# A change to a kernel

A Trainium2 kernel in raw Bass. Each change is traced through the code before it is run; then its result is given, and at the end why.

## The inputs

From the reference program:

~~~python
D_MODEL = 1024
BATCH = 1
SEQ = 1024
DEPTH = 1
N_META = 16
HG_HEADS = 8
HG_DK = 128
HG_DV = D_MODEL // HG_HEADS
HG_KWIDTH = HG_HEADS * HG_DK
HG_VWIDTH = HG_HEADS * HG_DV
CHUNK = 64
SUB = 16
POOL_WINDOWS = (2, 4, 8, 16)
POOL_GROUPS = len(POOL_WINDOWS)
POOL_WIDTH = D_MODEL
POOL_GDIM = POOL_WIDTH // POOL_GROUPS
EPS = 1e-6
IN_SIZES = (HG_KWIDTH, HG_KWIDTH, HG_VWIDTH, HG_VWIDTH, POOL_WIDTH, POOL_WIDTH, D_MODEL, D_MODEL)
IN_COLS = sum(IN_SIZES)
kernel_name = 'hybrid_hgrn2_pool_block'
_drawn_inputs = setup_inputs
def setup_inputs(seed: int = 0) -> dict:
    key = jax.random.key(seed)
    ks = jax.random.split(key, 13)
    nrm = jax.random.normal
    d = D_MODEL
    f32 = jnp.float32
    return {
        'x': nrm(ks[0], (BATCH, SEQ, d), f32),
        'meta_tokens': nrm(ks[1], (N_META, d), f32),
        'norm_w': 1.0 + 0.02 * nrm(ks[2], (DEPTH, d), f32),
        'w_in': nrm(ks[3], (DEPTH, d, IN_COLS), f32) * d ** -0.5,
        'b_in': 0.01 * nrm(ks[4], (DEPTH, IN_COLS), f32),
        'lb_logits': 0.1 * nrm(ks[5], (DEPTH + 1, HG_KWIDTH), f32),
        'hg_norm_w': 1.0 + 0.02 * nrm(ks[6], (DEPTH, HG_VWIDTH), f32),
        'pool_w': nrm(ks[7], (DEPTH, POOL_GROUPS, POOL_GDIM, POOL_GDIM), f32) * POOL_GDIM ** -0.5,
        'pool_scale': 1.0 + 0.02 * nrm(ks[8], (DEPTH, POOL_WIDTH), f32),
        'w_down_hg': nrm(ks[9], (DEPTH, HG_VWIDTH, d), f32) * HG_VWIDTH ** -0.5,
        'w_down_pool': nrm(ks[10], (DEPTH, POOL_WIDTH, d), f32) * POOL_WIDTH ** -0.5,
        'w_out': nrm(ks[11], (DEPTH, d, d), f32) * d ** -0.5,
        'final_norm_w': 1.0 + 0.02 * nrm(ks[12], (d,), f32),
    }
def setup_inputs(seed=0):
    import zlib
    import numpy as np
    out = dict(_drawn_inputs(seed))
    spreads = {}
    factors = {'meta_tokens': 4.583,
     'norm_w': 3.662,
     'b_in': 6.119,
     'hg_norm_w': 8.0,
     'pool_scale': 8.0,
     'final_norm_w': 2.89}
    for name, (base, spread) in spreads.items():
        noise = np.random.default_rng([zlib.crc32(name.encode()), seed]).standard_normal(out[name].shape)
        drawn = base * np.exp(spread * noise) if base else spread * noise
        out[name] = jnp.asarray(drawn.astype(out[name].dtype))
    for name, factor in factors.items():
        out[name] = (out[name] * factor).astype(out[name].dtype)
    return out
~~~

## The kernel

This version passes the check below. Parts that the changes do not touch are left out, as marked.

~~~python
from contextlib import ExitStack
import concourse.bass as bass
from concourse import mybir
ALU = mybir.AluOpType
ACT = mybir.ActivationFunctionType
AX = mybir.AxisListType
F32 = mybir.dt.float32
F32R = mybir.dt.float32r
U8 = mybir.dt.uint8
P = 128
D = 1024
NK = D // P
# ... lines 13 to 16 left out
CHUNKS = SEQ // P
LEVELS = 7
STEPS = 6
HALF = 512
# ... lines 21 to 25 left out
S1, S2, S3, S4 = range(4)
SUM_OF = {2: S2, 3: S1, 4: S3, 5: S4}
R_B11, R_B21, R_V6, R_V5, R_V7, R_B22, R_V4 = range(7)
SUM_MADE = {S1: 1, S3: 2, S2: 3, S4: 4}
EARLY = 2
EARLY_SUMS = [(p, s) for p in range(EARLY) for s in (S1, S2, S4)]
RING = 4
# ... lines 33 to 46 left out
PAIRS = pair_table()
N_PAIRS = len(PAIRS)
P_POOL, P_MM, P_MH, P_DH, P_DP = 18, 26, 28, 32, 36
LAST = N_PAIRS - 1
OUT = N_PAIRS
OUT_PAIRS = range(OUT, OUT + 4)
FINAL = OUT + 3
LATE = (OUT, OUT + 1)
# ... lines 55 to 58 left out
ORDER += [(p, i) for i in (0, 1, 5, 3, 2, 4, 6) for p in LATE]
ORDER += [(OUT + 2, i) for i in range(PRODUCTS)]
ORDER += [(FINAL, i) for i in (0, 1, 2, 3, 5, 4, 6)]
POS = {key: n for n, key in enumerate(ORDER)}
N_PROD = len(ORDER)
ADD_ORDER = [(0, 11), (0, 22), (1, 11), (0, 12), (1, 22), (1, 12)]
ADD_ORDER += [(p, c) for p in range(2, N_PAIRS) for c in (11, 22, 12)]
ADD_ORDER += [(p, c) for c in (11, 12, 22) for p in LATE]
ADD_ORDER += [(OUT + 2, 11), (OUT + 2, 22), (OUT + 2, 12), (FINAL, 11), (FINAL, 12), (FINAL, 22)]
ADDED = {key: n + 1 for n, key in enumerate(ADD_ORDER)}
COPY_ORDER = [(p, c) for c in (1, 5, 2) for p in range(EARLY)]
COPY_ORDER += [(p, c) for p in range(2, N_PAIRS) for c in (1, 2, 5)]
COPY_ORDER += [(p, c) for c in (1, 5, 2) for p in LATE]
COPY_ORDER += [(p, c) for p in (OUT + 2, FINAL) for c in (1, 2, 5)]
COPIED = {key: n + 1 for n, key in enumerate(COPY_ORDER)}
META_PAIRS = [p for p in range(N_PAIRS) if PAIRS[p][0] in ("FV", "U")]
META_AT = {p: n for n, p in enumerate(META_PAIRS)}
META_IN = {p: 1 if p >= 18 else 0 for p in META_PAIRS}
QUARTERS = ((0, 0), (1, 1), (0, 1), (1, 0))
SPILLED = [(p, x) for p in range(N_PAIRS) for x in range(4) if PAIRS[p][1 + QUARTERS[x][0]][0] in (MP, MH)]
# ... lines 79 to 81 left out
SQUARES = [(p, n, t) for n, t in ((0, 0), (0, 1), (1, 1), (1, 0)) for p in LATE]
SQUARES += [(OUT + 2, n, t) for n, t in QUARTERS]
SQUARES += [(FINAL, 0, 0), (FINAL, 0, 1), (FINAL, 1, 1), (FINAL, 1, 0)]
SQUARED = {key: n + 1 for n, key in enumerate(SQUARES)}
ROWS = [(p, n) for n in range(2) for p in LATE] + [(p, n) for p in (OUT + 2, FINAL) for n in range(2)]
# ... lines 87 to 115 left out
def hybrid_block(nc, x, meta, norm_w, wstream, pool_w, b_in, lb_logits, hg_norm_w, pool_scale, final_norm_w, out):
    names = ExitStack()
    with names:
        sem_names = [
# ... lines 120 to 133 left out
            "out_b12_loaded", "out_b12_negated", "out_v5_added", "out_v7_added", "out_loaded0", "out_loaded1", "out_loaded2", "out_loaded3", "out_loaded4", "out_loaded5",
            "out_loaded6", "out_sum_made",
            "g_loaded0", "g_loaded1", "part_made", "part_stored0", "part_stored1", "part_stored2", "part_stored3",
            "sp_loaded0", "sp_loaded1", "sp_loaded2", "m_made",
            "fnw_loaded", "xr_loaded", "z_done", "z_squared",
            "res_added00", "res_added01", "res_added10", "res_added11", "res_added20", "res_added21", "res_added30",
            "res_added31", "z_mean", "z_rstd", "z_left_mean", "z_root",
            "z_weighted", "row_left_done", "row_right_done", "left_stored0", "left_stored1", "right_stored0",
            "right_stored1",
        ]
        S = {n: names.enter_context(nc.semaphore(n)) for n in sem_names}
        tokens = x
        here = [16512]
        def at(name, shape, dtype, offset=None):
            size = 4 if dtype != U8 else 1
            for n in shape[1:]:
                size *= n
            if offset is None:
                offset = here[0]
                here[0] += (size + 31) // 32 * 32
            assert offset + size <= 229368, (name, offset + size)
            return nc.alloc_sbuf_tensor_at(name, shape, dtype, offset=offset)
# ... lines 156 to 161 left out
        o_ms = at("o_ms", [P, CHUNKS], F32)
        o_rs = at("o_rs", [P, CHUNKS], F32)
        minus_half = at("minus_half", [P, 16], F32)
        ident = at("ident", [P, P], F32)
# ... lines 166 to 176 left out
        raws = at("raws", [P, RAWS, D], F32)
# ... lines 178 to 213 left out
        xsq = at("xsq", [P, D], F32, scratch - 8192)
        xin = [at(f"xin{n}", [P, D], F32, (scratch, scratch + 4096, scratch + 8192, fg_at, scratch - 4096)[n])
               for n in range(5)]
        raw_early = at("raw_early", [P, D], F32, vt_at)
        b12_whole = at("b12_whole", [P, KH, HALF], F32, R_AT + R_V7 * 16384)
        sums_early = [at(f"sum_early{n}", [P, HALF], F32, scratch + 4160 + 2048 * n) for n in range(4)]
        nw = at("nw", [P, D], F32, scratch + 12288)
        hrow = at("hrow", [P, 2, D], F32, scratch + 16384)
# ... lines 222 to 245 left out
        side = work + 5 * 8192
        zu = [at(f"zu{n}", [P, HALF], F32, work + 1536 + 2048 * n) for n in range(4)]
        zq = [at(f"zq{n}", [P, HALF], F32, side + 2048 * n) for n in range(4)]
        gate_in = [at(f"gate_in{n}", [P, HALF], F32, side + 8192 + 2048 * n) for n in range(2)]
        sp_in = [at(f"sp_in{n}", [P, HALF], F32, side - 8192 + 2048 * n) for n in range(3)]
        pt_in = [at(f"pt_in{n}", [P, HALF], F32, side + (-2048, 8192, 10240)[n]) for n in range(3)]
        mm = at("mm", [P, NK, SEQ], F32, work)
        m = [mm[:, n, :] for n in range(NK)]
        b12_out = at("b12_out", [P, KH, HALF], F32, side)
        out_sums = [at(f"out_sum{n}", [P, HALF], F32, ring_at + RING * 4096 + 2048 * n) for n in range(4)]
# ... lines 256 to 268 stand in the diff
                (FINAL, 0, 0): right_of(6), (FINAL, 0, 1): right_of(7),
                (FINAL, 1, 1): behind(0), (FINAL, 1, 0): behind(1)}
        z = {key: at(f"z{key[0]}{key[1]}{key[2]}", [P, HALF], F32, place) for key, place in z_at.items()}
        xr_at = {(1, 0): behind(2), (1, 1): behind(3), (0, 0): behind(4), (0, 1): behind(5)}
# ... lines 273 to 275 left out
        z_rs = at("z_rs", [P, CHUNKS], F32, work + 53248 + 96)
        z_left = at("z_left", [P, CHUNKS], F32, work + 53248 + 128)
        z_root = at("z_root", [P, CHUNKS], F32, work + 53248 + 160)
        z_part = at("z_part", [P, CHUNKS], F32, work + 53248 + 192)
        acc = [names.enter_context(nc.psum_tensor(f"acc{n}", [P, HALF], F32)) for n in range(4)]
        levels = names.enter_context(nc.psum_tensor("levels", [P, 2, HALF], F32))
# ... lines 282 to 287 stand in the diff
        a_dram = nc.dram_tensor("a_spill", [NK, 2, P, HALF], F32, kind="Internal").ap()
        c_dram = nc.dram_tensor("c_spill", [NK, 2, P, HALF], F32, kind="Internal").ap()
        gate_dram = {MP: nc.dram_tensor("smp_spill", [NK, 2, P, HALF], F32, kind="Internal").ap(),
# ... lines 291 to 304 left out
        left_stored = (S["left_stored0"], S["left_stored1"])
        right_stored = (S["right_stored0"], S["right_stored1"])
# ... lines 307 to 323 left out
        def sum_made(p, s):
            if p >= OUT:
                return sums_before(p) + (S3, S1, S2, S4).index(s) + 1
# ... lines 327 to 338 left out
        def bank_of(p, i):
            if p == 1 and i in (3, 5):
                return lev
            if p in (OUT + 1, FINAL) and i in (1, 3, 5):
                return misc[0] if i == 1 else lev
            return acc[p % 2] if i in (0, 2, 4, 6) else acc[2] if i == 1 else acc[3]
        def quarter(p, n, t):
# ... lines 346 to 348 left out
            s, sm = slice(t * HALF, (t + 1) * HALF), slice(META + t * HALF, META + (t + 1) * HALF)
# ... lines 350 to 368 left out
        def turned(p, n):
            bank = misc[0] if p == 0 else acc[(p + 1) % 2]
# ... lines 371 to 373 left out
        def bias_of(p, n):
            if p >= OUT:
                return None
            mat, blk = PAIRS[p][1 + n]
            return None if isinstance(mat, str) else bias[:, blk, mat:mat + 1]
# ... lines 379 to 425 left out
        def _(sp):
            def load_raw(b):
                if b >= RAWS:
                    p, n = divmod(b - RAWS, 2)
                    sp.wait_ge(S["sums_made"], sums_before(max(p + 1, EARLY)))
                    sp.wait_ge(S["w_lo"], POS[p, 6 if n else 1] + 1)
                    if p in META_AT:
                        sp.wait_ge(S["meta_mm"], META_AT[p] + 1)
                sp.dma_start(raw[b % RAWS][:, :], wstream[b]).then_inc(raw_loaded[b % RAWS], 16)
            def load_x(i):
                if i >= 5:
                    sp.wait_ge(S["h_row"], 5 if i == 8 else i - 4)
                sp.dma_start(xin[xin_slot(i)][:, :], tokens[(i - 1) * P:i * P, :]).then_inc(x_loaded[xin_slot(i)], 16)
            sp.dma_start(xin[0][0:META, :], meta[:, :]).then_inc(x_loaded[0], 16)
# ... lines 440 to 449 left out
            sp.dma_start(raw_early[:, :], wstream[3]).then_inc(S["early_loaded"], 16)
            load_x(8)
            def begin_third(p):
                if p:
                    sp.wait_ge(S["h_row"], 8)
                sp.dma_start((sums_early if p else sums)[S3][:, :], wstream[2 * p + 1][:, 0:HALF]) \
# ... lines 456 to 458 left out
            def load_gate(u):
                n, t = QUARTERS[u % 4]
                after(sp, S["part_made"], u - 1)
                sp.wait_ge(spill_stored[u % 4], 16 * STORES_OF[P_MH + u // 4, u % 4])
                sp.dma_start(gate_in[u % 2][:, :], gate_dram[MH][2 * (u // 4) + n, t]).then_inc(g_loaded[u % 2], 16)
            def load_merge(u):
                n, t = QUARTERS[u % 4]
                if u == 0:
                    sp.wait_ge(S["r_lo"], 7 + R_V5 + 1)
                elif u == 1:
                    sp.wait_ge(S["part_made"], 16)
                sp.wait_ge(part_stored[u % 4], 16 * (u // 4 + 1))
                after(sp, S["m_made"], u - 2)
                blk = 2 * (u // 4) + n
                sp.dma_start(sp_in[u % 3][:, :], gate_dram[MP][blk, t]).then_inc(sp_loaded[u % 3], 16)
                sp.dma_start(pt_in[u % 3][:, :], part_dram[blk, t]).then_inc(sp_loaded[u % 3], 16)
            def out_operand(dst, h, n):
                b = 2 * N_PAIRS + 4 * n + 2 * h
                return sp.dma_start(dst.rearrange("p (b k) c -> p b (k c)", b=2), wstream[b:b + 2].rearrange("b p c -> p b c"))
            def load_slot(slot):
                h, n = ((0, 0), (1, 0), (1, 1), (0, 0), (1, 1), (1, 1), (1, 0))[slot]
                sp.wait_ge(S["mm_done"], POS[LAST, slot] + 1)
                out_operand(r_lo_f[slot][:, :, :], h, n).then_inc(out_loaded[slot], 16)
            for b in range(3, 2 * N_PAIRS):
# ... lines 483 to 487 left out
                if n == 1 and P_DH <= p:
                    for u in range(1 if gate_first else 0, 4):
                        if p < P_DP:
                            load_gate(4 * (p - P_DH) + u)
                        else:
                            load_merge(4 * (p - P_DP) + u)
                if n == 1 and p == P_DP + 1:
                    for x in range(4):
                        sp.wait_ge(part_stored[x], 64)
                    out_operand(b12_out[:, :, :], 0, 1).then_inc(S["out_b12_loaded"], 16)
            load_merge(12)
            load_merge(13)
# ... lines 500 to 509 stand in the diff
                    for k in range(2):
                        sp.wait_ge(left_stored[k], 32)
                        sp.wait_ge(right_stored[k], 32)
                    for r, c in ((0, 0), (0, 1), (1, 1), (1, 0)):
                        rows = out_block(FINAL, r)
                        sp.dma_start(xr[r, c][:, :], tokens[rows * P:(rows + 1) * P, c * HALF:(c + 1) * HALF]) \
# ... lines 516 to 522 stand in the diff
        @block.gpsimd
        def _(pool):
            steps = Steps(pool, S["pool_step"])
            steps.mark(pool.memset(ident[:, :], 0.0))
# ... lines 527 to 533 left out
            pool.affine_select(out=ident[:, :], in_=ident[:, :], compare_op=ALU.not_equal, fill=1.0, base=0,
# ... lines 535 to 555 left out
            def spread_masks():
# ... lines 557 to 559 left out
                for g in range(GROUPS):
                    rows = slice(g * GROUP, (g + 1) * GROUP)
# ... lines 562 to 564 left out
            def make_third(p):
                pool.wait_ge(third_begun[p], 16)
                pool.dma_start((sums_early if p else sums)[S3][:, :], wstream[2 * p][:, 0:HALF], accum_op=ALU.add) \
# ... lines 568 to 601 left out
            def o_rstd(r):
                pool.wait_ge(S["o_mean"], r + 1)
                pool.tensor_tensor(o_rs[:, :], o_ms[:, :], minus_half[:, 0:CHUNKS], ALU.pow).then_inc(S["o_rstd"], 1)
# ... lines 605 to 609 left out
            def store_spill(p, x):
                n, t = QUARTERS[x]
                mat, blk = PAIRS[p][1 + n]
# ... lines 613 to 617 left out
                pool.dma_start(gate_dram[mat][blk, t], quarter(p, n, t)).then_inc(spill_stored[x], 16)
# ... lines 619 to 655 left out
            def z_rstd(n):
                pool.wait_ge(S["z_mean"], n + 1)
                pool.tensor_tensor(z_rs[:, n:n + 1], z_ms[:, n:n + 1], minus_half[:, 0:1], ALU.pow) \
                    .then_inc(S["z_rstd"], 1)
            def add_negated(slot, added):
                pool.wait_ge(out_loaded[slot], 16)
                pool.wait_ge(S["out_b12_negated"], 1)
                pool.dma_start(r_lo_f[slot][:, :, :], b12_out[:, :, :], accum_op=ALU.add).then_inc(added, 16)
            add_negated(3, S["out_v5_added"])
            add_negated(5, S["out_v7_added"])
            residual(OUT, 0, 0)
            residual(OUT + 1, 0, 0)
            pool.wait_ge(S["out_v5_added"], 16)
            pool.wait_ge(S["out_v7_added"], 16)
            pool.dma_start(fnw[:, :], final_norm_w[0:1, :].to_broadcast([P, D])).then_inc(S["fnw_loaded"], 16)
# ... lines 671 to 678 stand in the diff
            z_rstd(2)
            z_rstd(3)
            for n, t in QUARTERS:
                residual(OUT + 2, n, t)
            z_rstd(4)
            z_rstd(5)
        @block.scalar
        def _(act):
            steps = Steps(act, S["act_step"])
            act.dma_start(nw[:, :], norm_w[0:1, :].to_broadcast([P, D])).then_inc(S["norm_row_loaded"], 16)
            act.dma_start(logits[:, :, :], lb_logits[:, :, :]).then_inc(S["logits_loaded"], 16)
            def high(o):
                p, i = ORDER[o]
                if i in SUM_OF:
                    if p < EARLY and i == 4:
                        act.wait_ge(third_made[p], 16)
                    else:
                        act.wait_ge(S["sums_made"], sum_made(p, SUM_OF[i]))
                elif p >= OUT:
                    act.wait_ge(S["m_made"], m_count(p, 0 if i == 0 else 1))
                else:
                    n = 1 if i == 6 else 0
                    act.wait_ge(raw_loaded[(2 * p + n) % RAWS], raw_count(p, n))
                after(act, S["mm_done"], o - RING + 1)
                act.activation(high_of(o), operand(o), ACT.Copy).then_inc(S["w_hi"], 1)
# ... lines 704 to 717 left out
            def first_tile(i):
                act.wait_ge(S["h_tr"], i + 1)
                lower, upper = banks_of(i, P)
                c = slice((i - 1) * P, i * P)
# ... lines 722 to 724 left out
            def second_tile(i):
                act.wait_ge(S["h_tr"], i + 1)
                lower, upper = banks_of(i, P)
                c = slice((i - 5) * P, (i - 4) * P)
# ... lines 729 to 731 left out
            def v6_high(n):
                c = slice(n * 2 * P, (n + 1) * 2 * P)
                act.wait_ge(S["v6_made"], n + 1)
                act.activation(r_hi[R_V6][:, :, c], v6_whole[:, :, c], ACT.Copy).then_inc(S["v6_hi"], 1)
            def v5_high(n):
                c = slice(n * 2 * P, (n + 1) * 2 * P)
                act.wait_ge(S["v5_made"], 2 * n + 2)
                act.activation(r_hi[R_V5][:, :, c], r_lo_f[R_V6][:, :, c], ACT.Copy).then_inc(S["v5_hi"], 1)
            def v7_high(n):
                c = slice(n * 2 * P, (n + 1) * 2 * P)
                act.wait_ge(S["v7_made"], n + 1)
                act.activation(r_hi[R_V7][:, :, c], r_lo_f[R_V7][:, :, c], ACT.Copy).then_inc(S["v7_hi"], 1)
            def v4_high(n):
                c = slice(n * 2 * P, (n + 1) * 2 * P)
# ... lines 746 to 764 left out
            def copy_late_fifth(p):
                act.wait_ge(S["mm_done"], POS[p, 5] + 1)
                leave(fifth_of(p)[:, :], bank_of(p, 5)[:, :], None).then_inc(S["copied"], 1)
# ... lines 768 to 775 left out
            def last_quarter(p):
# ... lines 777 to 823 left out
                else:
                    if p == OUT:
                        act.wait_ge(S["m_made"], 16)
# ... lines 827 to 864 left out
            def during(p, i):
                if i == 0:
                    extra(p - 1, 2)
                    last_quarter(p - 1)
                elif i == 1:
                    copy_first(p)
                    if p in META_AT and META_IN[p] == 0:
                        meta_copy(p)
                elif i == 2 and p in META_AT and META_IN[p] == 1:
                    meta_copy(p)
                elif i == 3:
                    copy_second(p)
                    extra(p, 0)
                elif i == 4:
                    copy_fifth(p)
                elif i == 5 and p in META_AT:
                    meta_place(p, 0)
                elif i == 6:
                    extra(p, 1)
                    if p in META_AT:
                        meta_place(p, 1)
                if POS[p, i] + 3 < N_PROD:
                    high(POS[p, i] + 3)
# ... lines 888 to 907 left out
            def gates(j):
                one = slice(j, j + 1)
# ... lines 910 to 1014 left out
            for j in range(1, HEADS + 1):
                p, q, r = fv(j), qg(j), j - 1
                if r:
                    prepare_even(r)
                    prepare_odd(r)
                    for i in range(4):
                        during(p, i)
                during(p, 4)
                copy_v(r)
                during(p, 5)
                during(p, 6)
                for i in range(5):
                    during(q, i)
# ... lines 1028 to 1033 left out
                during(q, 5)
                gate_sigmoid(r, q)
                during(q, 6)
# ... lines 1037 to 1050 left out
            for p in range(P_POOL, P_MH):
                for i in range(PRODUCTS):
                    during(p, i)
# ... lines 1054 to 1073 left out
            for p in range(P_MH, LAST):
                for i in range(PRODUCTS):
                    during(p, i)
# ... lines 1077 to 1087 left out
            def out_operand_high(slot):
                if slot < 3:
                    act.wait_ge(out_loaded[slot], 16)
                elif slot in (3, 5):
                    act.wait_ge(S["out_v5_added"] if slot == 3 else S["out_v7_added"], 16)
                else:
                    act.wait_ge(S["out_sum_made"], 1 if slot == 4 else 2)
                act.activation(r_hi[slot][:, :, :], r_lo_f[slot][:, :, :], ACT.Copy).then_inc(S["r_hi"], 1)
            def square_z(p, n, t):
                v, x = SQUARED[p, n, t], QUARTERS.index((n, t))
                if p == FINAL:
                    act.wait_ge(S["z_done"], v - SQUARED[FINAL, 0, 0] + 1)
# ... lines 1100 to 1108 stand in the diff
            def row_left(n):
                p, blk = ROWS[n]
# ... lines 1111 to 1121 stand in the diff
                act.wait_ge(S["z_squared"], max(SQUARED[p, blk, 0], SQUARED[p, blk, 1]))
                act.wait_ge(S["z_left_mean"], n - ROOT_FROM + 1)
# ... lines 1124 to 1179 stand in the diff
            copy_second(p)
            high(POS[p, 6])
            row_left(2)
            row_left(3)
            copy_fifth(p)
# ... lines 1185 to 1201 stand in the diff
            square_z(FINAL, 0, 0)
            copy_fifth(FINAL)
            square_z(FINAL, 0, 1)
            root_z(6)
            row_left(6)
            square_z(FINAL, 1, 1)
            square_z(FINAL, 1, 0)
            root_z(7)
            row_left(7)
        @block.tensor
        def _(pe):
# ... lines 1213 to 1268 left out
            def half(p, i, part):
                slot, bank = POS[p, i] % RING, bank_of(p, i)
                if part == 0:
# ... lines 1272 to 1281 left out
                    elif i == 3 and (p < EARLY or p in LATE):
# ... lines 1283 to 1295 left out
                    elif i == 5 and p == OUT:
                        pe.wait_ge(S["added"], ADDED[LAST, 12])
# ... lines 1298 to 1342 left out
            def v_transposes(r):
# ... lines 1344 to 1351 left out
                pe.transpose(small[0:META, VM], vt[:, 0:META], ident[:, :]).then_inc(S["v_tr"], 1)
# ... lines 1353 to 1380 left out
            def k_transposes(r):
# ... lines 1382 to 1385 left out
                pe.transpose(small[0:META, KM], kt[:, 0:META], ident[:, :]).then_inc(S["k_tr"], 1)
# ... lines 1387 to 1482 left out
        def _(dve):
# ... lines 1484 to 1509 left out
            def b21_low(i):
                c = slice((i - 1) * P, i * P)
# ... lines 1512 to 1515 left out
            def piece(i):
                return slice((i - 5) * P, (i - 4) * P)
# ... lines 1518 to 1521 left out
            def two(n):
                return slice(n * 2 * P, (n + 1) * 2 * P)
# ... lines 1524 to 1559 left out
            def low(o):
                dve.wait_ge(S["w_hi"], o + 1)
                dve.tensor_tensor(low_of(o), operand(o), high_of(o).bitcast(F32), ALU.subtract).then_inc(S["w_lo"], 1)
            def early_sum(p, s):
                a11, a12 = raw_half(p, 0, 0), raw_half(p, 0, 1)
                a21, a22 = (raw_early[:, 0:HALF], raw_early[:, HALF:D]) if p else (raw_half(0, 1, 0), raw_half(0, 1, 1))
                made, done = (sums_early if p else sums), S["sums_made"]
                if s == S1:
# ... lines 1568 to 1574 left out
                elif s == S2:
                    dve.wait_ge(done, sum_made(p, S1))
                    a, b = made[S1][:, :], a11
                else:
                    dve.wait_ge(done, sum_made(p, S2))
                    a, b = made[S2][:, :], a12
                dve.tensor_tensor(made[s][:, :], a, b, ALU.add).then_inc(done, 1)
            def weight_sums(p):
# ... lines 1583 to 1587 left out
                dve.tensor_tensor(sums[S1][:, :], a21, a22, ALU.add).then_inc(done, 1)
                dve.tensor_tensor(sums[S3][:, :], a11, a21, ALU.add).then_inc(done, 1)
                dve.wait_ge(done, sum_made(p, S1))
                dve.tensor_tensor(sums[S2][:, :], sums[S1][:, :], a11, ALU.add).then_inc(done, 1)
                dve.wait_ge(done, sum_made(p, S2))
                dve.tensor_tensor(sums[S4][:, :], sums[S2][:, :], a12, ALU.add).then_inc(done, 1)
            def quarter_free(p, x):
                kind, g = kind_of(p), (p - P_POOL) // 2
                n, t = QUARTERS[x]
                if p == FINAL and x == 1:
                    dve.wait_ge(left_stored[0], 32)
                elif p == 0:
                    dve.wait_ge(S["sums_made"], len(EARLY_SUMS)) if n else dve.wait_ge(S["h_row"], 4)
                elif p == 1 and n == 0:
                    dve.wait_ge(S["h_row"], CHUNKS + 1)
                elif kind == "FV" and n == 1 or p == 16 and n == 1:
                    after(dve, S["v_tr"], p // 2)
# ... lines 1605 to 1633 left out
            def add_11(p):
                quarter_free(p, 0)
                dve.wait_ge(S["mm_done"], POS[p, 1] + 1)
                dve.wait_ge(S["copied"], COPIED[p, 1])
                dve.tensor_tensor(quarter(p, 0, 0), bank_of(p, 1)[:, :], first[:, :], ALU.add).then_inc(S["added"], 1)
            def add_22(p):
                quarter_free(p, 1)
                dve.wait_ge(S["mm_done"], POS[p, 4] + 1)
                if p < EARLY or p in LATE:
                    dve.wait_ge(S["fifth_made"], p + 1 if p < EARLY else EARLY + p - OUT + 1)
                else:
                    dve.wait_ge(S["copied"], COPIED[p, 5])
                dve.scalar_tensor_tensor(quarter(p, 1, 1), bank_of(p, 4)[:, :], -1.0, fifth_of(p)[:, :], ALU.mult,
                                         ALU.add).then_inc(S["added"], 1)
            def add_12(p):
                quarter_free(p, 2)
                dve.wait_ge(S["mm_done"], POS[p, 3 if p < EARLY or p in LATE else 5] + 1)
                dve.wait_ge(S["copied"], COPIED[p, 2])
                dve.tensor_tensor(quarter(p, 0, 1), bank_of(p, 5)[:, :], second_of(p)[:, :], ALU.add).then_inc(S["added"], 1)
# ... lines 1653 to 1783 left out
            def mean_o(r):
# ... lines 1785 to 1787 left out
                dve.tensor_scalar(o_ms[:, :], o_ss[:, :], 1.0 / P, EPS, ALU.mult, ALU.add).then_inc(S["o_mean"], 1)
# ... lines 1789 to 1803 left out
            def gated_o(r):
                dve.wait_ge(S["gate_done"], 2 * r + 2)
                dve.wait_ge(S["o_tr"], r + 1)
                for q in range(2):
                    g = gt[:, q * HALF:(q + 1) * HALF]
                    dve.tensor_tensor(g, misc[q][:, :], g, ALU.mult).then_inc(S["a_made"], 1)
# ... lines 1810 to 1959 left out
            def during(p, i):
                if i == 2:
                    add_11(p)
                elif i == 5:
                    add_22(p)
                elif i == 6:
                    add_12(p)
                ahead(p, i)
                if i == 5 and p < LAST:
                    weight_sums(p + 1)
# ... lines 1970 to 2089 left out
            def merged(p, x):
# ... lines 2091 to 2096 left out
                dve.tensor_tensor(v, v, pt_in[u % 3][:, :], ALU.add).then_inc(S["m_made"], 1)
            def use(p, x):
                if PAIRS[p][0] == "DH":
                    gated_part(p, x)
                elif PAIRS[p][0] == "DP":
                    merged(p, x)
            def change(f):
# ... lines 2104 to 2128 left out
                use(p, 3)
# ... lines 2130 to 2133 left out
                add_11(q)
                add_22(q)
# ... lines 2136 to 2138 left out
                add_12(q)
                weight_sums(q + 1)
                ahead(q, 6)
                use(q, 0)
            for p in range(P_MH, P_DH - 1):
                for i in range(PRODUCTS):
                    during(p, i)
# ... lines 2146 to 2148 left out
            for i in range(PRODUCTS):
                during(P_DH + 1, i)
                if i in (0, 1, 3):
                    use(P_DH, (i + 3) // 2)
                if i in (3, 5, 6):
                    use(P_DH + 1, (0, 1, 2)[(3, 5, 6).index(i)])
            for i in range(PRODUCTS):
                during(P_DH + 2, i)
                if i == 0:
                    use(P_DH + 1, 3)
                elif i == 2:
                    use(P_DH + 2, 0)
                elif i == 4:
                    stage_sum(1, R_V5)
                elif i == 5:
                    use(P_DH + 2, 1)
                elif i == 6:
                    use(P_DH + 2, 2)
                    stage_sum(1, R_V7)
            change(1)
            for i in range(PRODUCTS):
                during(P_DP + 1, i)
                if i in (0, 1, 3):
                    use(P_DP, (i + 3) // 2)
                elif i == 4:
                    use(P_DP + 1, 0)
                elif i == 6:
                    use(P_DP + 1, 1)
            for i in range(PRODUCTS):
                during(P_DP + 2, i)
                if i < 2:
                    use(P_DP + 1, 2 + i)
                elif i == 3:
                    use(P_DP + 2, 0)
                elif i == 6:
                    use(P_DP + 2, 1)
            def out_operand_low(slot):
                dve.wait_ge(S["r_hi"], 14 + slot + 1)
                dve.tensor_tensor(r_lo[slot][:, :, :], r_lo_f[slot][:, :, :], r_hi[slot][:, :, :].bitcast(F32), ALU.subtract) \
                    .then_inc(S["r_lo"], 1)
            def out_sum(slot):
                dve.wait_ge(out_loaded[slot], 16)
                v = r_lo_f[slot][:, :, :]
                if slot == 4:
                    dve.wait_ge(S["out_v5_added"], 16)
                else:
                    dve.wait_ge(S["out_sum_made"], 1)
                dve.scalar_tensor_tensor(v, r_lo_f[3 if slot == 4 else 4][:, :, :], -1.0, v, ALU.mult, ALU.subtract) \
                    .then_inc(S["out_sum_made"], 1)
            def token_sum(p, s):
                made, done = [in_blocks(v[:, :]) for v in sums_of(p)], S["sums_made"]
                a11, a12, a21, a22 = (tokens_of_m(p, n, h) for n in range(2) for h in range(2))
                dve.wait_ge(S["m_made"], m_count(p, 0 if s == S3 else 1))
                if s == S3:
                    if p in LATE:
                        dve.wait_ge(S["w_lo"], POS[LAST, 6] + 1)
                    a, b = a11, a21
                elif s == S1:
                    a, b = a21, a22
                elif s == S2:
                    dve.wait_ge(done, sum_made(p, S1))
                    a, b = made[S1], a11
                else:
                    dve.wait_ge(done, sum_made(p, S2))
                    a, b = made[S2], a12
                dve.tensor_tensor(made[s], a, b, ALU.add).then_inc(done, 1)
            def late_fifth(p):
                dve.wait_ge(S["mm_done"], POS[p, 3] + 1)
                dve.wait_ge(S["copied"], COPIED[p, 5])
                dve.tensor_tensor(fifth_of(p)[:, :], fifth_of(p)[:, :], bank_of(p, 3)[:, :], ALU.subtract) \
                    .then_inc(S["fifth_made"], 1)
            def weigh_left(n):
# ... lines 2221 to 2229 stand in the diff
                dve.wait_ge(S["z_squared"], max(SQUARED[p, blk, 0], SQUARED[p, blk, 1]))
                steps.mark(dve.tensor_tensor(z_ms[:, one], z_ss[:, 0, t:t + 1], z_ss[:, 1, t:t + 1], ALU.add))
                steps.settle()
                dve.tensor_scalar(z_ms[:, one], z_ms[:, one], 1.0 / D, EPS, ALU.mult, ALU.add) \
                    .then_inc(S["z_mean"], 1)
            def scale_from_root(n):
                p, blk = ROWS[n]
                t, one, c = out_block(p, blk), slice(n, n + 1), 1 - blk
                dve.wait_ge(S["z_squared"], SQUARED[p, blk, 1 - c])
                dve.tensor_scalar(z_left[:, one], z_ss[:, 1 - c, t:t + 1], 1.0 / D, EPS, ALU.mult, ALU.add) \
                    .then_inc(S["z_left_mean"], 1)
                dve.wait_ge(S["z_squared"], SQUARED[p, blk, c])
                dve.wait_ge(S["z_left_mean"], n - ROOT_FROM + 1)
                steps.mark(dve.scalar_tensor_tensor(z_ms[:, one], z_ss[:, c, t:t + 1], 1.0 / D, z_left[:, one], ALU.mult,
                                                    ALU.add))
                dve.wait_ge(S["z_root"], n - ROOT_FROM + 1)
                steps.mark(dve.reciprocal(z_root[:, one], z_root[:, one]))
                steps.settle()
                steps.mark(dve.scalar_tensor_tensor(z_part[:, one], z_root[:, one], z_ms[:, one], z_root[:, one], ALU.mult,
                                                    ALU.mult))
                steps.settle()
                steps.mark(dve.tensor_scalar(z_part[:, one], z_part[:, one], -0.5, 1.5, ALU.mult, ALU.add))
                steps.settle()
# ... lines 2253 to 2261 stand in the diff
                dve.wait_ge(S["xr_loaded"], 64)
                dve.wait_ge(S["added"], ADDED[FINAL, 12 if t and not n else 22 if t else 11])
                dve.tensor_tensor(v, v, xr[n, t][:, :], ALU.add).then_inc(S["z_done"], 1)
            def final_quarter():
                v = z[FINAL, 1, 0][:, :]
                dve.wait_ge(right_stored[0], 32)
# ... lines 2268 to 2271 left out
            during(LAST, 0)
            use(LAST - 1, 2)
            during(LAST, 1)
            use(LAST - 1, 3)
# ... lines 2276 to 2373 stand in the diff
    import concourse.bacc as bacc
    from concourse.bass_utils import run_bass_kernel_spmd
    def blocks(w):
# ... lines 2377 to 2380 left out
    mats["out"] = inputs["w_out"][0].reshape(4, 2, P, 2, HALF).transpose(3, 0, 2, 1, 4).reshape(8, P, D)
    arrays = {
# ... lines 2383 to 2391 left out
        "final_norm_w": inputs["final_norm_w"].reshape(1, D),
# ... lines 2393 to 2399 left out
    args["out"] = nc.dram_tensor("out_z", (SEQ, D), F32, kind="ExternalOutput").ap()
    hybrid_block(nc, **args)
    r = run_bass_kernel_spmd(nc, [fed], core_ids=[0])
    return r.results[0]["out_z"].reshape(1, SEQ, D)
~~~

## The check

Each version is built for the chip and then run in the instruction-level simulator with its race detector on. The run must end, and the outputs must be finite and agree with the reference within bounds. A version can fail by a data race, a semaphore race, a deadlock, NaN or inf, wrong values, a read of memory that it has not written, or a refusal by the build. The simulator fills memory that was never written with NaN and refuses most reads of bytes that still belong to an earlier tile.

## Change 1, to the kernel above

~~~diff
--- before.py
+++ after.py
@@ -256,13 +256,12 @@
         out_second = at("out_second", [P, HALF], F32, ring_at + RING * 4096 + 8192)
         out_fifth = at("out_fifth", [P, HALF], F32, ring_at + RING * 4096 + 10240)
         fnw = at("fnw", [P, D], F32, side)
-        zsq = at("zsq", [P, HALF], F32, side + 4096)
         def behind(n):
             return work + (32768 + 2048 * n if n < 4 else 49152 + 2048 * (n - 4))
         def right_of(k):
             return work + 4096 * k + 2048
-        z_at = {(OUT, 0, 0): behind(0), (OUT, 0, 1): behind(1), (OUT, 1, 0): behind(2), (OUT, 1, 1): behind(3),
-                (OUT + 1, 0, 0): behind(4), (OUT + 1, 0, 1): behind(5),
+        z_at = {(OUT, 0, 0): behind(4), (OUT, 0, 1): behind(0), (OUT, 1, 0): behind(2), (OUT, 1, 1): behind(3),
+                (OUT + 1, 0, 0): behind(5), (OUT + 1, 0, 1): behind(1),
                 (OUT + 1, 1, 0): right_of(0), (OUT + 1, 1, 1): right_of(1),
                 (OUT + 2, 0, 0): right_of(2), (OUT + 2, 0, 1): right_of(3),
                 (OUT + 2, 1, 1): right_of(4), (OUT + 2, 1, 0): right_of(5),
@@ -282,6 +281,7 @@
         lev, small = levels[:, 0, :], levels[:, 1, :]
         miscs = names.enter_context(nc.psum_tensor("miscs", [P, 2, HALF], F32))
         misc = (miscs[:, 0, :], miscs[:, 1, :])
+        zsq = misc[1]
         VM, KM, KVM = slice(128, 256), slice(256, 384), slice(384, 512)
         h_banks = ((misc[0], misc[1]), (lev, small))
         mix_banks = (lev, small, misc[0], misc[1])
@@ -500,10 +500,13 @@
             load_slot(0)
             load_merge(14)
             load_slot(1)
+            load_merge(15)
+            load_slot(3)
             load_slot(2)
-            load_merge(15)
-            for slot in range(3, 7):
-                load_slot(slot)
+            load_slot(4)
+            sp.wait_ge(S["out_v5_added"], 16)
+            load_slot(5)
+            load_slot(6)
             for n, (p, blk) in enumerate(ROWS):
                 t = out_block(p, blk)
                 if n == 4:
@@ -516,7 +519,8 @@
                             .then_inc(S["xr_loaded"], 16)
                 sp.wait_ge(S["row_right_done"], n + 1)
                 after(sp, right_stored[n % 2], 16 * (n // 2))
-                sp.dma_start(out[t * P:(t + 1) * P, HALF:D], z[p, blk, 1][:, :]).then_inc(right_stored[n % 2], 16)
+                sp.dma_start(out[t * P:(t + 1) * P, (1 - blk) * HALF:(2 - blk) * HALF], z[p, blk, 1 - blk][:, :]) \
+                    .then_inc(right_stored[n % 2], 16)
             for k in range(2):
                 sp.wait_ge(left_stored[k], 16 * (CHUNKS // 2))
                 sp.wait_ge(right_stored[k], 16 * (CHUNKS // 2))
@@ -671,8 +675,8 @@
             residual(OUT, 0, 1)
             residual(OUT + 1, 0, 1)
             residual(OUT, 1, 1)
+            z_rstd(0)
             residual(OUT + 1, 1, 1)
-            z_rstd(0)
             z_rstd(1)
             residual(OUT, 1, 0)
             residual(OUT + 1, 1, 0)
@@ -1100,9 +1104,6 @@
                 else:
                     act.wait_ge(res_added[x][p % 2], res_count(p))
                 after(act, S["z_squared"], v - 1)
-                if v == 1:
-                    act.wait_ge(S["out_v5_added"], 16)
-                    act.wait_ge(S["out_v7_added"], 16)
                 b = out_block(p, n)
                 act.activation(zsq[:, :], z[p, n, t][:, :], ACT.Square, accum_out=z_ss[:, t, b:b + 1]) \
                     .then_inc(S["z_squared"], 1)
@@ -1111,11 +1112,11 @@
                 t = out_block(p, blk)
                 act.wait_ge(S["z_weighted"], n + 1)
                 act.wait_ge(S["z_rstd"], n + 1)
-                v = z[p, blk, 0][:, :]
+                v = z[p, blk, blk][:, :]
                 act.activation(v, v, ACT.Copy, scale=z_rs[:, n:n + 1]).then_inc(S["row_left_done"], 1)
                 after(act, left_stored[n % 2], 16 * (n // 2))
                 act.wait_ge(S["row_left_done"], n + 1)
-                act.dma_start(out[t * P:(t + 1) * P, 0:HALF], v).then_inc(left_stored[n % 2], 16)
+                act.dma_start(out[t * P:(t + 1) * P, blk * HALF:(blk + 1) * HALF], v).then_inc(left_stored[n % 2], 16)
             def root_z(n):
                 p, blk = ROWS[n]
                 t = out_block(p, blk)
@@ -1124,56 +1125,55 @@
                 c = 1 - blk
                 act.activation(z_root[:, n:n + 1], z_ss[:, c, t:t + 1], ACT.Sqrt, scale=1.0 / D,
                                bias=z_left[:, n:n + 1]).then_inc(S["z_root"], 1)
-            for i in range(4):
+            for i in range(5):
                 during(LAST, i)
             out_operand_high(0)
-            during(LAST, 4)
-            out_operand_high(1)
+            during(LAST, 5)
             act.wait_ge(S["out_b12_loaded"], 16)
             act.activation(b12_out[:, :, :], b12_out[:, :, :], ACT.Copy, scale=-1.0).then_inc(S["out_b12_negated"], 1)
-            during(LAST, 5)
-            out_operand_high(2)
-            during(LAST, 6)
+            out_operand_high(1)
             last_quarter(LAST)
             p, q = LATE
+            high(POS[p, 1])
             high(POS[q, 1])
             copy_first(p)
+            out_operand_high(2)
             high(POS[p, 5])
+            out_operand_high(3)
             high(POS[q, 5])
+            copy_late_fifth(p)
+            high(POS[p, 3])
             copy_first(q)
-            high(POS[p, 3])
             high(POS[q, 3])
-            copy_late_fifth(p)
-            out_operand_high(3)
+            copy_late_fifth(q)
             high(POS[p, 2])
-            copy_late_fifth(q)
             high(POS[q, 2])
             out_operand_high(4)
             high(POS[p, 4])
+            square_z(p, 0, 0)
             high(POS[q, 4])
             out_operand_high(5)
             copy_second(p)
             high(POS[p, 6])
-            square_z(p, 0, 0)
+            out_operand_high(6)
             copy_second(q)
             high(POS[q, 6])
-            out_operand_high(6)
             square_z(q, 0, 0)
             high(POS[OUT + 2, 0])
             square_z(p, 0, 1)
-            high(POS[OUT + 2, 1])
             square_z(q, 0, 1)
             last_quarter(p)
-            high(POS[OUT + 2, 2])
             square_z(p, 1, 1)
             row_left(0)
+            high(POS[OUT + 2, 1])
             last_quarter(q)
+            high(POS[OUT + 2, 2])
+            square_z(q, 1, 1)
             high(POS[OUT + 2, 3])
-            square_z(q, 1, 1)
-            row_left(1)
             p = OUT + 2
             copy_first(p)
             high(POS[p, 4])
+            row_left(1)
             square_z(OUT, 1, 0)
             high(POS[p, 5])
             square_z(OUT + 1, 1, 0)
@@ -1185,17 +1185,17 @@
             high(POS[FINAL, 0])
             square_z(p, 0, 0)
             high(POS[FINAL, 1])
+            act.activation(o_ms[:, 0:1], ident[:, 0:1], ACT.Sqrt)
             high(POS[FINAL, 2])
-            square_z(p, 1, 1)
             last_quarter(p)
             high(POS[FINAL, 3])
-            square_z(p, 0, 1)
-            act.activation(o_ms[:, 0:1], ident[:, 0:1], ACT.Sqrt)
+            square_z(p, 1, 1)
             copy_first(FINAL)
             high(POS[FINAL, 5])
+            square_z(p, 0, 1)
             high(POS[FINAL, 4])
+            square_z(p, 1, 0)
             row_left(4)
-            square_z(p, 1, 0)
             copy_second(FINAL)
             high(POS[FINAL, 6])
             row_left(5)
@@ -2221,9 +2221,9 @@
                 p, blk = ROWS[n]
                 if n == 0:
                     dve.wait_ge(S["fnw_loaded"], 16)
-                dve.wait_ge(S["z_squared"], SQUARED[p, blk, 0])
-                v = z[p, blk, 0][:, :]
-                dve.tensor_tensor(v, v, fnw[:, 0:HALF], ALU.mult).then_inc(S["z_weighted"], 1)
+                dve.wait_ge(S["z_squared"], SQUARED[p, blk, blk])
+                v = z[p, blk, blk][:, :]
+                dve.tensor_tensor(v, v, fnw[:, blk * HALF:(blk + 1) * HALF], ALU.mult).then_inc(S["z_weighted"], 1)
             def mean_z(n):
                 p, blk = ROWS[n]
                 t, one = out_block(p, blk), slice(n, n + 1)
@@ -2253,9 +2253,9 @@
                 dve.tensor_tensor(z_rs[:, one], z_part[:, one], z_root[:, one], ALU.mult).then_inc(S["z_rstd"], 1)
             def write_right(n):
                 p, blk = ROWS[n]
-                v, one = z[p, blk, 1][:, :], slice(n, n + 1)
+                v, one = z[p, blk, 1 - blk][:, :], slice(n, n + 1)
                 dve.wait_ge(S["z_rstd"], n + 1)
-                dve.scalar_tensor_tensor(v, v, z_rs[:, one], fnw[:, HALF:D], ALU.mult, ALU.mult) \
+                dve.scalar_tensor_tensor(v, v, z_rs[:, one], fnw[:, (1 - blk) * HALF:(2 - blk) * HALF], ALU.mult, ALU.mult) \
                     .then_inc(S["row_right_done"], 1)
             def add_residual(n, t):
                 v = z[FINAL, n, t][:, :]
@@ -2276,98 +2276,102 @@
             during(LAST, 2)
             during(LAST, 3)
             use(LAST, 0)
-            out_operand_low(0)
             during(LAST, 4)
             token_sum(OUT, S3)
-            during(LAST, 5)
+            add_22(LAST)
+            low(POS[OUT + 1, 0])
+            out_operand_low(0)
             use(LAST, 1)
-            out_operand_low(1)
             add_12(LAST)
             use(LAST, 2)
             low(POS[OUT, 1])
             token_sum(OUT, S1)
-            use(LAST, 3)
             low(POS[OUT + 1, 1])
+            out_operand_low(1)
             token_sum(OUT, S2)
             token_sum(OUT, S4)
             low(POS[OUT, 5])
+            out_operand_low(2)
             for s in (S3, S1, S2, S4):
                 token_sum(OUT + 1, s)
-            out_operand_low(2)
             low(POS[OUT + 1, 5])
             add_11(OUT)
             low(POS[OUT, 3])
             out_sum(4)
-            low(POS[OUT + 1, 3])
             out_operand_low(3)
             add_11(OUT + 1)
+            low(POS[OUT + 1, 3])
             low(POS[OUT, 2])
+            out_sum(6)
+            out_operand_low(4)
             low(POS[OUT + 1, 2])
-            out_sum(6)
+            low(POS[OUT, 4])
             late_fifth(OUT)
-            out_operand_low(4)
-            low(POS[OUT, 4])
+            out_operand_low(5)
             late_fifth(OUT + 1)
+            use(LAST, 3)
+            add_12(OUT)
             low(POS[OUT + 1, 4])
-            add_12(OUT)
-            out_operand_low(5)
+            add_22(OUT)
             low(POS[OUT, 6])
             add_12(OUT + 1)
+            out_operand_low(6)
+            add_22(OUT + 1)
             low(POS[OUT + 1, 6])
-            add_22(OUT)
-            out_operand_low(6)
             low(POS[OUT + 2, 0])
-            add_22(OUT + 1)
+            for s in (S3, S1, S2):
+                token_sum(OUT + 2, s)
             weigh_left(0)
             mean_z(0)
             low(POS[OUT + 2, 1])
-            for s in (S3, S1, S2, S4):
-                token_sum(OUT + 2, s)
+            token_sum(OUT + 2, S4)
+            weigh_left(1)
+            mean_z(1)
             low(POS[OUT + 2, 2])
             write_right(0)
-            weigh_left(1)
-            mean_z(1)
             low(POS[OUT + 2, 3])
-            add_11(OUT + 2)
             write_right(1)
             low(POS[OUT + 2, 4])
+            weigh_left(2)
+            add_11(OUT + 2)
+            weigh_left(3)
+            mean_z(2)
             low(POS[OUT + 2, 5])
-            weigh_left(2)
-            mean_z(2)
+            write_right(2)
+            mean_z(3)
+            for s in (S3, S1):
+                token_sum(FINAL, s)
             low(POS[OUT + 2, 6])
-            write_right(2)
-            weigh_left(3)
-            mean_z(3)
+            write_right(3)
+            for s in (S2, S4):
+                token_sum(FINAL, s)
             low(POS[FINAL, 0])
             add_22(OUT + 2)
-            for s in (S3, S1, S2, S4):
-                token_sum(FINAL, s)
             low(POS[FINAL, 1])
-            write_right(3)
             add_12(OUT + 2)
+            weigh_left(4)
             low(POS[FINAL, 2])
             low(POS[FINAL, 3])
-            weigh_left(4)
+            weigh_left(5)
             low(POS[FINAL, 5])
+            mean_z(4)
             add_11(FINAL)
             add_residual(0, 0)
             low(POS[FINAL, 4])
-            mean_z(4)
+            write_right(4)
+            mean_z(5)
             low(POS[FINAL, 6])
-            write_right(4)
-            weigh_left(5)
-            mean_z(5)
             write_right(5)
+            weigh_left(6)
             add_12(FINAL)
             add_residual(0, 1)
-            weigh_left(6)
             scale_from_root(6)
+            add_22(FINAL)
             write_right(6)
-            add_22(FINAL)
             add_residual(1, 1)
+            weigh_left(7)
             final_quarter()
             scale_from_root(7)
-            weigh_left(7)
             write_right(7)
 def kernel(**inputs):
     import numpy as np
~~~

### Trace

1. Hunks in order.
- Layout: `zsq` leaves SBUF; z(OUT,0,0) goes to behind(4), z(OUT,0,1) to behind(0), z(OUT+1,0,0) to behind(5), z(OUT+1,0,1) to behind(1).
- PSUM: `zsq = misc[1]`.
- SP: load_merge(15) and load_slot(3) move forward; a wait on out_v5_added precedes load_slot(5).
- SP stores: the "right" store takes column half 1-blk.
- Pool: z_rstd(0) goes before residual(OUT+1,1,1).
- ACT square_z: the waits on out_v5_added and out_v7_added are dropped at v == 1.
- ACT row_left: column half blk.
- ACT schedule: during(LAST,6) is dropped; copy_late_fifth(p) moves before copy_first(q); the out_operand_high and square_z calls move.
- DVE weigh_left and write_right: halves blk and 1-blk.
- DVE schedule: use(LAST,3), the out_sum, low, add and token_sum calls are reordered.
- The tables ORDER, ADD_ORDER, COPY_ORDER, SQUARES and ROWS are not touched.

2. `zsq` in misc[1]. ScalarE may write PSUM with a 4-byte dtype (the Trainium skill, "PSUM — Partial Sum Buffer"), and `zsq` is F32. Is the bank shared with another engine in the output stage? `bank_of` gives OUT+1 and FINAL misc[0] for i == 1 and lev for 3 and 5; the others use acc. No printed output product uses misc[1]. The old `zsq` at side+4096 lay inside b12_out (side to side+8192), which explains the dropped waits; fnw at side still waits for both additions on Pool. This closes.

3. z places against the merge inputs. behind(0), (1), (2) are sp_in[0], [1], [2]; behind(3) is pt_in[0]; behind(4) and behind(5) are pt_in[1] and pt_in[2]. Merge 13 uses slot 1, merge 14 slot 2, merge 15 slot 0. add_11(OUT) writes behind(4), last read by use(LAST,1); add_11(OUT+1) writes behind(5), last read by use(LAST,2). Both uses come earlier on DVE. use(LAST,3) reads behind(0) and behind(3), and add_12(OUT), which writes behind(0), follows it. The new places fit the later use(LAST,3). The rest of quarter_free is left out.

4. Reuse by FINAL. z(FINAL,1,1) is behind(0), which now held z(OUT,0,1), stored through right_stored[0]; yet `quarter_free` waits for left_stored[0]. z(FINAL,1,0) is behind(1), now row 1's right half, stored through right_stored[1]; yet `final_quarter` waits for right_stored[0]. Is either unordered? SP waits for all four semaphores at 32 before the xr loads, and DVE's add_residual(0,0) waits `xr_loaded` 64 before add_22(FINAL) and final_quarter. That chain closes both.

5. Row halves. For row 2, (OUT,1), weigh_left waits SQUARED[OUT,1,1] = 5 and multiplies z(OUT,1,1) by fnw[512:1024]; row_left stores columns 512 to 1023; write_right and SP take z(OUT,1,0) and columns 0 to 511. Row 7 does the same, and scale_from_root already uses c = 1-blk. The new square order on ACT for OUT+2 is (0,0), (1,1), (0,1), (1,0), which is QUARTERS. These agree.

6. Lows and highs. low(POS[OUT+1,0]) takes the place of ahead(LAST,5): in the old order, after during(LAST,5), the next low was (OUT,1), so ahead(LAST,5) supplied (OUT+1,0). high(POS[OUT,1]) replaces during(LAST,6), since POS+3 is (OUT,1). Slots 0 to 6 stay ascending on both engines. out_sum(4) still reads slot 3 before out_operand_low(3), and out_sum(6) reads slot 4 before out_operand_low(4).

7. Counts on `copied`. For the late pairs `COPY_ORDER += [(p, c) for c in (1, 5, 2) for p in LATE]`. With base b this gives COPIED[OUT,1] = b+1, COPIED[OUT+1,1] = b+2, COPIED[OUT,5] = b+3, COPIED[OUT+1,5] = b+4. The old ACT order was copy_first(OUT), copy_first(OUT+1), copy_late_fifth(OUT), copy_late_fifth(OUT+1), which agrees. The new order is copy_first(p), copy_late_fifth(p), high(POS[p,3]), copy_first(q), high(POS[q,3]), copy_late_fifth(q). `copy_late_fifth` ends in `.then_inc(S["copied"], 1)`, so b+2 is now reached by copy_late_fifth(OUT), before copy_first(OUT+1).

8. The consumer of b+2. add_11(OUT+1) runs `dve.wait_ge(S["copied"], COPIED[p, 1])`, so b+2, then reads `first[:, :]`, the buffer that the first copies fill. Does another wait bring copy_first(OUT+1) in front of it?
- `mm_done` at POS[OUT+1,1]+1 only shows that the product is in PSUM.
- DVE runs add_11(OUT), low(OUT,3), out_sum(4), out_operand_low(3), add_11(OUT+1), low(OUT+1,3).
- low(OUT,3) needs high(POS[p,3]), which ACT issues before copy_first(q).
- out_operand_low(3) needs out_operand_high(3), earlier still. out_sum(4) needs the slot 4 load and a Pool addition.
- high(POS[q,3]) is the first ACT item after copy_first(q) whose count DVE awaits, and its low now stands behind add_11(OUT+1). In the old order it stood before.
Nothing printed orders ACT's write of `first` for OUT+1 with DVE's read. The read can take OUT's data or overlap the write. Engines synchronize only through semaphores (the Trainium skill, "Trainium Architecture — The Big Picture"). The suspicion stands.

9. Counts on `added`. `ADD_ORDER += [(p, c) for c in (11, 12, 22) for p in LATE]` gives, from base a, (OUT,12) = a+3, (OUT+1,12) = a+4, (OUT,22) = a+5, (OUT+1,22) = a+6. The new DVE order is add_12(OUT), add_22(OUT), add_12(OUT+1), add_22(OUT+1). So a+4 is reached by add_22(OUT), before z(OUT+1,0,1) is written. A waiter using ADDED[OUT+1,12], as residual(OUT+1,0,1) on Pool probably does, would let its accumulating DMA meet DVE's write in behind(1). The body of `residual` is left out, so this is a likely second fault of the same kind.

10. Could a deadlock come first? load_merge(15) needs at most the count of use(LAST,0) or use(LAST,1), both earlier. token_sum(OUT,S1) already ran before use(LAST,3) in the old order. The z places of OUT+1 and OUT+2 in right_of(k) suggest that both late pairs take tokens 512 to 1023, while use(LAST,3) makes (1,0), tokens 0 to 511. SP's wait on out_v5_added needs slot 3 and the negated b12, both issued earlier. No cycle appears in the printed lines.

11. Weighing. The layout, the row halves and the stores hold together. The swapped `copied` count is met first and follows from printed waits: add_11(OUT+1) may read `first` while copy_first(OUT+1) is unordered with it. All increments come from one engine in its order, so the fault shows as unordered accesses to one SBUF buffer. The `added` swap follows behind it. The forecast is a data race.

Verdict before the run: it fails with a data race (chance of passing: 4 in 100).

### Result

The version failed with a data race.

~~~text
RaceCondition: Single-core race (core 0)
WRITE(first_94) without proper synchronization with prior op READ(first_94) which is DVE instruction #1216, but this WRITE is only synchronized with DVE instructions through #1212.
Prior Instruction I-12853 : DVE TensorTensor wait:S[copied]>=122 out=[dt.float32@z4100_183_set:[[512, 128], [1, 512]]] in=[dt.float32@miscs_set:[[1024, 128], [1, 512]], dt.float32@first_94_set:[[512, 128], [1, 512]]] op=AluOpType.add  update:S[added]++1
Current Instruction I-3067 : ACT Activation wait:S[added]>=121 out=[dt.float32@first_94_set:[[512, 128], [1, 512]]] in=[dt.float32@acc1_set:[[512, 128], [1, 512]], 0, 1, 0] func=ActivationFunctionType.Copy  update:S[copied]++1
~~~

## Trying a fix

Steps 7 and 8 found it: 122 on `copied` is `COPIED[OUT+1,1]`, awaited by DVE #1216, `add_11(OUT+1)`; 121 on `added` belongs to ACT's `copy_first(OUT+1)`. Both order tables must follow the new schedules, which keeps them; `ADD_ORDER` has step 9's slip.

~~~diff
--- before.py
+++ after.py
@@ -64,10 +64,10 @@
 ADD_ORDER = [(0, 11), (0, 22), (1, 11), (0, 12), (1, 22), (1, 12)]
 ADD_ORDER += [(p, c) for p in range(2, N_PAIRS) for c in (11, 22, 12)]
-ADD_ORDER += [(p, c) for c in (11, 12, 22) for p in LATE]
+ADD_ORDER += [(p, 11) for p in LATE] + [(p, c) for p in LATE for c in (12, 22)]
 ADD_ORDER += [(OUT + 2, 11), (OUT + 2, 22), (OUT + 2, 12), (FINAL, 11), (FINAL, 12), (FINAL, 22)]
 ADDED = {key: n + 1 for n, key in enumerate(ADD_ORDER)}
 COPY_ORDER = [(p, c) for c in (1, 5, 2) for p in range(EARLY)]
 COPY_ORDER += [(p, c) for p in range(2, N_PAIRS) for c in (1, 2, 5)]
-COPY_ORDER += [(p, c) for c in (1, 5, 2) for p in LATE]
+COPY_ORDER += [(p, c) for p in LATE for c in (1, 5)] + [(p, 2) for p in LATE]
 COPY_ORDER += [(p, c) for p in (OUT + 2, FINAL) for c in (1, 2, 5)]
 COPIED = {key: n + 1 for n, key in enumerate(COPY_ORDER)}
~~~

`add_11(OUT+1)` now waits for 123, which `copy_first(OUT+1)` raises, and (OUT,22) and (OUT+1,12) become 124 and 125 on `added`. Everything ACT needs before that copy stands earlier on DVE, so no cycle appears. The risk is a left-out line that counts without the tables, or a hidden fault in the moved z places or `zsq`. A pass is more likely than not. Chance of passing: 77 in 100.

The patched version failed with a data race.

~~~text
RaceCondition: Single-core race (core 0)
WRITE(z4011_182) without proper synchronization with prior op READ(pt_in0_167) which is DVE instruction #1227, but this WRITE is only synchronized with DVE instructions through #1226.
Prior Instruction I-12879 : DVE TensorTensor wait:S[vec_step]>=290 out=[dt.float32@mm_170_set+7168:[[8192, 128], [1, 512]]] in=[dt.float32@mm_170_set+7168:[[8192, 128], [1, 512]], dt.float32@pt_in0_167_set:[[512, 128], [1, 512]]] op=AluOpType.add  update:S[m_made]++1
[cut]
~~~

### A second try, on top of the first

The first fault is gone; one that it hid shows. z4011 is z(OUT,1,1) at behind(3), the bytes of pt_in[0]. DVE #1227, waiting for `vec_step` 290 and raising `m_made`, is the final add of merge 15 in `use(LAST, 3)`. The printed part covers DVE only through #1226; the rest, with the writer's own line, is cut, so the writer is likely `add_22(OUT)`. The change moved `use(LAST, 3)` from before the second OUT weight low to just before `add_12(OUT)`, so no printed wait between #1227 and that write counts its completion, and DVE order alone does not. The repair supplies a wait for all 16 merges. After `use(LAST, 3)` it keeps the new schedule and also covers behind(0), sp_in[0], for `add_12(OUT)`.

~~~diff
--- before.py
+++ after.py
@@ -2311,4 +2311,5 @@
             late_fifth(OUT + 1)
             use(LAST, 3)
+            dve.wait_ge(S["m_made"], 16)
             add_12(OUT)
             low(POS[OUT + 1, 4])
~~~

Four DP pairs with four merges each raise `m_made` to 16 in DVE's own order, all before the wait, so it cannot block for ever, and ACT's `last_quarter(OUT)` already waits for the same count. The write to behind(3) then follows #1227. What remains is a third fault behind this one: the adds and token sums of OUT+2 and FINAL also moved, and parts of `quarter_free` are left out. A pass is likely. Chance of passing: 77 in 100.

The patched version passed the check.

The patched version passed in the simulator; it was not run on a chip. The wait cures the second fault. By standing before `add_12(OUT)` it also holds that add until merge 15 is done; the message faulted only the write to behind(3). The `ADD_ORDER` line was not tested alone. "from before the second OUT weight low" is false: `use(LAST, 3)` stood after `low(POS[OUT, 1])`, which is OUT's second low by `ORDER`, and before `low(POS[OUT + 1, 1])`. The writer's name was a guess.

## Why change 1 failed

The rule comes from the code: `COPIED` gives a position in `COPY_ORDER`, so a wait on `copied` for that position by itself shows the copy done only if ACT issues the copy no later than there. Before the change the two orders agreed.

The second fault is, by the inferred writer, about one engine's own accesses: the check refused a write over bytes that an earlier DVE instruction reads as another tensor, because no wait showed that read complete and the place in DVE's order did not count. z(OUT,1,1) lay in behind(3) before the change too, but `use(LAST, 3)` then stood ahead of several lows and token sums. `add_22(OUT)` waits on `fifth_made`, which `late_fifth(OUT)` raises on DVE. In the old order `late_fifth(OUT)` stood after `use(LAST, 3)`, so its count came behind the last merge. With the merge moved behind `late_fifth(OUT)`, that wait no longer reaches its last add, and the added wait on `m_made` does.

A chip could be harmed by the first fault too: its engines synchronize only through semaphores, so DVE could add OUT's old product into OUT+1's quarter (not run). Whether a chip would be harmed by the second fault is not shown.

The trace in hindsight. The forecast was right, by the right cause. Step 7 found the swapped count and step 8 decided it by showing that no other printed wait orders add_11(OUT+1) after copy_first(OUT+1). Steps 7 and 8 hold, but step 3 closed too early, and step 11 repeats it where it says that the layout holds together. `use(LAST, 3)` reads pt_in[0] at behind(3), and z(OUT,1,1) lies there; of the two places that `use(LAST, 3)` reads, step 3 checked only the write to behind(0), and only by program order. The first try's run stopped there once the tables were mended, so the change carried this fault from the start, behind the first one.

The first result settles step 8's doubt: the read came before the write. Step 9's second fault, a+4 = 124 reached by add_22(OUT), was not run on its own. The patched version does not have it, since its `ADD_ORDER` lists 12 and 22 per late pair. Step 9 rested on the unprinted body of `residual`, step 6 on the unprinted `ahead`, and step 10 on a guess about token halves from the z places.

To carry over. When calls on one engine that increment a shared counter are reordered, compare the new issue order with the table that turns each call into a wait value. Recompute the count of every call that was swapped, and check whether a wait that once ordered the pair by another path has moved behind the reader. Do the same for two accesses of one engine: a read that moves closer to a write over its bytes may lose the indirect wait that showed it complete.
